# A change to a kernel

A Trainium2 kernel in raw Bass. Each change is traced through the code before it is run; then its result is given, and at the end why.

## The inputs

From the reference program:

~~~python
D_MODEL = 1024
BATCH = 1
SEQ = 256
DEPTH = 2
CTX_LEN = 256
GRID_W = 64
N_BRANCH = 3
BRANCH_W = D_MODEL // 2
RET_HEADS = 4
RET_DK = BRANCH_W // RET_HEADS
DIFF_HEADS = 4
DIFF_DV = BRANCH_W // DIFF_HEADS
DIFF_DQK = DIFF_DV // 2
MLP_GROUPS = 4
MLP_GW = BRANCH_W // MLP_GROUPS
CHUNK = 128
RET_CHUNK = 128
Q_BLOCK = 128
ROPE_BASE = 10000.0
EPS = 1e-6
KV_SIZES = (BRANCH_W, BRANCH_W, BRANCH_W, BRANCH_W)
REST_SIZES = (BRANCH_W,) * 7 + (N_BRANCH * D_MODEL,)
IN_SIZES = KV_SIZES + REST_SIZES
KV_COLS = 4 * BRANCH_W
IN_COLS = KV_COLS + 7 * BRANCH_W + N_BRANCH * D_MODEL
HEAD_DIM = 64
SB_HEADS = 8
FOX_HEADS = 8
DSA_HEADS = 8
DSA_KV_HEADS = 2
DSA_GROUP = DSA_HEADS // DSA_KV_HEADS
IDX_HEADS = 4
IDX_DIM = 64
BRANCH_WIDTH = SB_HEADS * HEAD_DIM
D_FF = 4 * D_MODEL
ROPE_THETA = 500000.0
ROT_DIM = HEAD_DIM // 4
TOPK_MAX = 256
NORM_EPS = 1e-6
COL_TOTAL = sum(COL_SIZES)
COL_SPLITS = tuple(sum(COL_SIZES[:i + 1]) for i in range(len(COL_SIZES) - 1))
def setup_inputs(seed=0):
    out = dict(first_inputs(seed))
    for name, value in second_inputs(seed + 1).items():
        if name != "x":
            out[name + "_2"] = value
    return out
def setup_inputs(seed=0):
    import zlib
    import numpy as np
    out = dict(_drawn_inputs(seed))
    spreads = {}
    factors = {'diff_lambda_k': 4.013, 'g_mix_2': 2.68, 'g_final_2': 2.712}
    for name, (base, spread) in spreads.items():
        noise = np.random.default_rng([zlib.crc32(name.encode()), seed]).standard_normal(out[name].shape)
        drawn = base * np.exp(spread * noise) if base else spread * noise
        out[name] = jnp.asarray(drawn.astype(out[name].dtype))
    for name, factor in factors.items():
        out[name] = (out[name] * factor).astype(out[name].dtype)
    return out
~~~

## The kernel

This version passes the check below. Parts that the changes do not touch are left out, as marked.

~~~python
import math
from contextlib import ExitStack, contextmanager
import numpy as np
import concourse.bass as bass
from concourse import mybir
F32, F32R, BF16, I32 = mybir.dt.float32, mybir.dt.float32r, mybir.dt.bfloat16, mybir.dt.int32
ACT, ALU, AX = mybir.ActivationFunctionType, mybir.AluOpType, mybir.AxisListType
P = 128
D = 1024
S = 256
TT = S // P
KT = D // P
CH = 512
SLAB_K = 2
MODZ, MODW, MODN = 8, 3, 256
SLOTS = 4
DEPTH = 2
W = 512
EPS = 1e-6
NEG = -1e30
TAKEN = -3e38
H1, DK1 = 4, 128
H2, DH = 8, 64
TOPK = min(256, S // 4)
FF = 4 * D
ROT = DH // 8
# ... lines 27 to 30 left out
QA, KA, VA, QB, KB, VB, FL, QC, KC, VC, QI, KI, WI, GL = np.cumsum(
# ... lines 32 to 37 left out
    def __call__(self, sem, n=1):
# ... lines 39 to 53 left out
def constants():
    p = np.arange(P)
    tok = np.arange(S, dtype=np.float32)
    rows, cols = (np.arange(S) // 64).astype(np.float32), (np.arange(S) % 64).astype(np.float32)
    def angles(dim):
        n = dim // 4
        inv = (np.float32(10000.0) ** (-np.arange(n, dtype=np.float32) / np.float32(n))).astype(np.float32)
        ang = np.concatenate([rows[:, None] * inv, cols[:, None] * inv], axis=-1)
        both = np.stack([np.cos(ang), np.sin(ang)], axis=1).astype(np.float32)
        return both.reshape(TT, P, 2, dim // 2).transpose(1, 0, 2, 3).reshape(P, -1)
    reach = np.stack([np.stack([S - 1 - tok, tok]), np.stack([tok + 1, S - tok])])
    reach = reach.reshape(2, 2, TT, P).transpose(3, 2, 0, 1).reshape(P, -1)
    later = (p[:, None] >= p[None, :]).astype(np.float32)
    upto = (np.arange(P)[:, None] <= np.arange(S)[None, :]).astype(np.float32)
    inv2 = (np.float32(500000.0) ** (-np.arange(0, 2 * ROT, 2, dtype=np.float32) / np.float32(2 * ROT)))
    pick = np.zeros((2, 2, 32, 2, 2), np.float32)
    for h in range(2):
# ... lines 71 to 79 stand in the diff
    dist = np.stack([np.where(f, i - j, 0), np.where(b, j - i, 0),
                     f * DK1 ** -0.5, b * DK1 ** -0.5], axis=1).astype(np.float32)
    head = np.zeros((P, NF, P), np.uint16)
    for h in range(NF):
        head[h:3 * PART:PART, h] = 0x3F80
    head = head.view(np.float32)
    half = np.stack([np.eye(P), np.where(p[None, :] > p[:, None], NEG, 0),
                     np.where(p[:, None] >= p[None, :], NEG, 0)], axis=1).astype(np.float32)
    return parts, dist.reshape(P, -1), head.reshape(P, -1), half.reshape(P, -1)
def packs(inp, parts, half):
    def by_part(a):
        return np.ascontiguousarray(a.reshape(-1, P).T)
    def spread(a):
        return np.tile(a.reshape(1, -1), (P, 1))
    cond = np.stack([by_part(inp["c"][0]), by_part(inp["c_ctx"])], axis=2).reshape(P, -1)
    small = [by_part(inp[k]) for k in ("b_mod", "g_pre", "g_post", "mlp_b_s", "g_mix_2", "g_mlp_2")]
    small += [spread(inp[k]) for k in ("ret_decay_logit", "b_forget_2")]
    stage = [half, spread(inp["diff_lambda_q"]), spread(inp["diff_lambda_k"])]
    return dict(cond=cond, small=np.concatenate(small, axis=1), stage=np.concatenate(stage, axis=1),
                const=np.concatenate(list(parts.values()), axis=1), pos=by_part(inp["positions_2"][0]))
def build(nc, g, out):
    sizes = {k: v.shape[1] for k, v in constants()[0].items()}
# ... lines 102 to 104 left out
    def sb(name, shape, dt=F32):
        size = int(np.prod(shape[1:])) * mybir.dt.size(dt)
# ... lines 107 to 110 left out
    with ExitStack() as ctx:
        def sem(name):
            return ctx.enter_context(nc.semaphore(name))
# ... lines 114 to 117 left out
        cx = sb("cx", [P, TT, D])
# ... lines 119 to 134 left out
        tT = sb("tT", [P, 4, H1, S])
        rtmp = sb("rtmp", [P, 4, W])
        stage = sb_at("stage", [P, 3 * P + 8 * DH], F32, place["rtmp"])
        dq = stage[:, 3 * P:3 * P + 4 * DH].rearrange("p (a n) -> p a n", a=4)
        dk = stage[:, 3 * P + 4 * DH:].rearrange("p (a n) -> p a n", a=4)
        decay = sb("decay", [P, H1, TT * S])
# ... lines 141 to 156 left out
        state = sb("state", [P, H1, 2, DK1])
        cdkT = sb("cdkT", [P, H1, S])
# ... lines 159 to 178 left out
        const = sb("const", [P, sum(sizes.values())])
        starts = np.cumsum([0, *sizes.values()]).tolist()
        cst = {k: const[:, at:at + n] for (k, n), at in zip(sizes.items(), starts)}
        half = sb("half", [P, 3, P], BF16)
        ident, later, every, upto = cst["ident"], cst["later"], cst["every"], cst["upto"]
        ident16, causal16, strict16 = half[:, 0], half[:, 1], half[:, 2]
        rope_r = cst["rope_r"].rearrange("p (t c n) -> p t c n", t=TT, c=2)
        rope_d = cst["rope_d"].rearrange("p (t c n) -> p t c n", t=TT, c=2)
        pick = cst["pick"].rearrange("p (h a) -> p h a", h=2)
        modw = sb("modw", [P, MODW, SLAB_K, CH])
        modrow = sb_at("modrow", [P, 4, MODN], F32, eb)
# ... lines 190 to 192 left out
        modG = sb("modG", [P, DEPTH, KT, 2])
        n_small = DEPTH * (24 + 8 + 8 + 4 + 8 + 8 + 8 + NF)
        small = sb("small", [P, n_small])
        sm_at = np.cumsum([0, DEPTH * 24, DEPTH * 8, DEPTH * 8, DEPTH * 4, DEPTH * 8, DEPTH * 8, DEPTH * 8]).tolist()
        bmodT = small[:, sm_at[0]:sm_at[1]].rearrange("p (l k) -> p l k", l=DEPTH)
        gpreT = small[:, sm_at[1]:sm_at[2]].rearrange("p (l k) -> p l k", l=DEPTH)
        gpostT = small[:, sm_at[2]:sm_at[3]].rearrange("p (l k) -> p l k", l=DEPTH)
        bs = small[:, sm_at[3]:sm_at[4]].rearrange("p (l a) -> p l a", l=DEPTH)
        gT = small[:, sm_at[4]:sm_at[6]].rearrange("p (a l k) -> p a l k", a=2, l=DEPTH)
        logits = small[:, sm_at[6]:sm_at[7]]
        bfg = small[:, sm_at[7]:].rearrange("p (l n) -> p l n", l=DEPTH)
# ... lines 204 to 208 left out
        lgt = sb("lgt", [P, 6, DEPTH * 8])
        lg = sb("lg", [P, DEPTH, 2, H1])
        reachv = sb("reachv", [P, 4, 2, H1])
        lam = sb("lam", [P, 4])
        nlam = sb("nlam", [P, DEPTH])
# ... lines 214 to 219 left out
        gate2 = [sb_at(f"gate2_{n}", [P, TT, CH], F32, at) for n, at in enumerate((
            zb + 33792, zb + 37888, tb + 25600, place["cx"], place["cx"] + 4096))] + [gate2_5]
        assert TT * GL * 4 <= 33792
        posi = sb("posi", [P, TT], I32)
        ang = sb("ang", [P, 4, TT, ROT])
        rope_2 = sb("rope_2", [P, TT, 2, ROT])
# ... lines 226 to 231 left out
        g_banks = ctx.enter_context(nc.psum_tensor("G", [P, 4, CH], F32))
        a_banks = ctx.enter_context(nc.psum_tensor("A", [P, 4, CH], F32))
        G = [g_banks[:, i] for i in range(4)]
        A = [a_banks[:, i] for i in range(4)]
# ... lines 236 to 238 left out
        HB_DOWN = [A[0], A[1], A[2], G[2]]
        PAIR = [a_banks[:, 0:2], g_banks[:, 2:4]]
        OUT = [A[2], A[3]]
# ... lines 242 to 247 stand in the diff
        mod_used, mod_copied = sem("mod_used"), sem("mod_copied")
        gate_ready = sem("gate_ready")
        gate_copied, squared = sem("gate_copied"), sem("squared")
# ... lines 251 to 255 left out
        lg_exp, lg_ready, lam_dot, lam_exp = sem("lg_exp"), sem("lg_ready"), sem("lam_dot"), sem("lam_exp")
        ang_ready, sin_ready = sem("ang_ready"), sem("sin_ready")
# ... lines 258 to 261 left out
        decay_exp, decay_built, reach_ready = (sem(n) for n in (
            "decay_exp", "decay_built", "reach_ready"))
        rms_ready, norm_ready, h_turned, h_high, h_split = (sem(n) for n in (
            "rms_ready", "norm_ready", "h_turned", "h_high", "h_split"))
# ... lines 266 to 285 left out
        sm_scores, sm_max, sm_exp, sm_turned, sm_copied = (sem(n) for n in (
            "sm_scores", "sm_max", "sm_exp", "sm_turned", "sm_copied"))
        sm_normed, heads_out = sem("sm_normed"), sem("heads_out")
# ... lines 289 to 295 stand in the diff
        assert TOPK == 8 * H2
        NARROW = (GL - FL - CH) // 2
        assert FL + CH + 2 * NARROW == GL and NARROW % 2 == 0
# ... lines 299 to 305 left out
        block = ctx.enter_context(nc.Block())
        @block.sync
        def _(sp):
            w = Tally(sp)
            def slab(mat, row, col, slot, n=CH):
                sp.wait_ge(lo_ready, w(lo_ready))
                src = mat[bass.ds(row, SLAB_K * P), bass.ds(col, n)].rearrange("(k p) n -> p k n", p=P)
                sp.dma_start(raw[:, slot, :, 0:n], src).then_inc(raw_full[slot], 16)
# ... lines 314 to 320 left out
            def mod_slab():
# ... lines 322 to 325 left out
                src = flat["w_mod"][l * D + q * SLAB_K * P:l * D + (q + 1) * SLAB_K * P, c * CH:(c + 1) * CH]
                src = src.rearrange("(k p) n -> p k n", p=P)
                if i < 4 * SLOTS:
                    if i >= MODZ:
                        sp.wait_ge(mod_used, w(mod_used))
                    sp.dma_start(modz[:, i % MODZ], src).then_inc(modz_full[i % MODZ], 16)
                else:
# ... lines 333 to 336 left out
                    sp.dma_start(modw[:, i % MODW], src).then_inc(modw_full[i % MODW], 16)
# ... lines 338 to 363 left out
            for l in range(DEPTH):
# ... lines 365 to 405 left out
        def _(act):
            w = Tally(act)
            def link(ins):
                ins.then_inc(act_step, 1)
                act.wait_ge(act_step, w(act_step))
# ... lines 411 to 447 left out
            def norm(src):
                for t in range(TT):
                    ins = act.activation(junk[:], src[:, t], ACT.Square, accum_out=ss[:, t:t + 1])
                    link(ins)
                act.activation(rms[:, 0:TT], ss[:, 0:TT], ACT.Sqrt, bias=eps[:], scale=1.0 / D).then_inc(rms_ready, 1)
            def turned_high(scale, shift, banks=HB, quarters=range(4), high=h_pairs[0]):
                for q in quarters:
                    act.wait_ge(h_turned, w(h_turned))
# ... lines 456 to 461 left out
                    ins.then_inc(h_high, 1)
# ... lines 463 to 476 left out
            def square_sum(src, t, n):
                part = ss[:, 2 * n + t:2 * n + t + 1]
                act.activation(junk[:, n * CH:(n + 1) * CH], src, ACT.Square, accum_out=part).then_inc(squared, 1)
# ... lines 480 to 490 left out
            def merge(more, in_first, final=False, beside=None, first=0, edge=None):
# ... lines 492 to 520 left out
                for n in range(D // CH):
                    act.wait_ge(weights_used, w(weights_used))
                    split(2 * n)
                    for t in range(TT):
# ... lines 525 to 535 stand in the diff
            def tables(l):
                at = 0
                for part in dist_parts[l]:
                    n = part.shape[1] * TT * S
                    act.dma_start(part[:].rearrange("p a n -> p (a n)"), g["k_dist"][:, at:at + n]).then_inc(tables_in, 16)
                    at += n
                act.dma_start(wsins[l][:], g["mlp_w_s"][l].rearrange("a i j -> i a j")).then_inc(tables_in, 16)
            def mod_copy(bank, dst):
                act.wait_ge(mod_used, w(mod_used, SLOTS))
                act.activation(dst, bank[:, 0:MODN], ACT.Copy).then_inc(mod_copied, 1)
            def setup_rest():
                act.wait_ge(lg_ready, w(lg_ready))
# ... lines 548 to 563 stand in the diff
                stream_high(n, range(4) if n == 0 else (2, 3))
# ... lines 565 to 570 stand in the diff
                    for h in heads:
                        if h >= 2:
                            act.wait_ge(decay_built, w(decay_built))
                        act.activation(e[:, h % 2, 0], dists[l][0], ACT.Exp, scale=lg[:, l, 0, h:h + 1])
                        act.activation(e[:, h % 2, 1], dists[l][1], ACT.Exp, scale=lg[:, l, 1, h:h + 1]).then_inc(decay_exp, 1)
                if is_x:
                    pass_by(0)
                else:
# ... lines 579 to 584 stand in the diff
                            ins = act.activation(reachv[:, a, d], lg[:, l, d], ACT.Exp,
                                                 scale=cst["reach"][:, 2 * a + d:2 * a + d + 1])
                    ins.then_inc(reach_ready, 1)
                heads_dst = [((cdkT[:] if a == 2 and not is_x else tT[:, a])[:, 2 * b:2 * b + 2], DH ** -0.5 if a == 3 else 1.0)
# ... lines 589 to 604 left out
                           .then_inc(turned_copied, 1)
                        stream_high(3, (s - 1,))
                ctx_values = [cdv[:, t] for t in range(TT)]
# ... lines 608 to 630 stand in the diff
                    for h in range(H1):
                        act.wait_ge(state_sum, w(state_sum))
                        act.activation(state[:, h].rearrange("p d n -> p (d n)"), A[h % 4][:, 0:2 * DK1], ACT.Copy,
                                       scale=DK1 ** -0.5).then_inc(state_copied, 1)
                if is_x:
                    pass_by(0)
                else:
# ... lines 638 to 643 stand in the diff
                    act.wait_ge(x_updated, w(x_updated))
                    norm(x)
                    copy_states()
                    decays((2, 3), l)
# ... lines 648 to 667 left out
                for i in range(2 * (H1 + 1)):
                    late_slab(i, late_dst, G[2:4])
                m = H1 * TT
                nk = 2 * S if is_x else S
                late = 2 * (H1 + 1)
                if n == 3:
                    act.wait_ge(decay_built, w(decay_built, 2))
                for i in range(m + 2):
                    if i >= 2:
# ... lines 677 to 679 left out
                        act.activation(rtmp[:, 2 + t, h * P:(h + 1) * P], G[i % 2][:, 0:P], ACT.Square,
                                       accum_out=ss[:, 8 + t * H1 + h:9 + t * H1 + h]).then_inc(diff_read, 1)
# ... lines 682 to 726 left out
                def beside_merge(u):
                    if u < 2:
                        sigmoid(1 + 2 * u)
                    if u == 2 and n == 0:
                        act.wait_ge(x_in, w(x_in, 16))
                    if u == 2 and n < 2:
                        norm(cx if is_x else x)
                    if u == 3 and n == 1:
                        reach(1)
                        act.wait_ge(tables_in, w(tables_in, 16 * N_TABLE[1]))
# ... lines 737 to 751 left out
            def layer(l):
# ... lines 753 to 820 left out
                norm(x)
                if l == DEPTH - 1:
# ... lines 823 to 857 left out
                for t in range(TT):
                    for n in range(D // CH):
                        if t == TT - 1:
                            act.wait_ge(weights_used, w(weights_used))
                            if l < DEPTH - 1:
                                split(2 * n)
                        act.wait_ge(ff_done, w(ff_done))
                        if l == DEPTH - 1:
# ... lines 866 to 869 left out
                if l < DEPTH - 1:
                    act.wait_ge(x_updated, w(x_updated, 2))
            for l in range(DEPTH):
                layer(l)
        @block.vector
        def _(dve):
            w = Tally(dve)
            def link(ins):
                ins.then_inc(dve_step, 1)
                dve.wait_ge(dve_step, w(dve_step))
            def norm(src):
                dve.wait_ge(rms_ready, w(rms_ready))
                link(dve.reciprocal(rstd[:, 0:TT], rms[:, 0:TT]))
                for t in range(TT):
                    dve.tensor_scalar(normed[:, t], src[:, t], rstd[:, t:t + 1], None, ALU.mult).then_inc(norm_ready, 1)
            def stream_low(n, quarters):
                a = 0 if PASSES[n][0] else 1
                turned_low(lambda k: modT[:, 1, k, a:a + 1], lambda k: modT[:, 0, k, a:a + 1], HB if n == 0 else HB_EDGE,
                           quarters, h_ctx_pairs if n == 2 else h_pairs)
# ... lines 889 to 903 stand in the diff
                    ins.then_inc(h_split, 1)
            def token_scale():
                dve.wait_ge(rms_ready, w(rms_ready))
                dve.reciprocal(rstd[:, 0:TT], rms[:, 0:TT]).then_inc(rstd_ready, 1)
            def gate_rows(bank, at, l):
                link(dve.tensor_tensor(modG[:, l], mod_ps(bank, KT, at), bmodT[:, l, 2 * KT:].unsqueeze(2).to_broadcast([P, KT, 2]), ALU.add))
# ... lines 910 to 912 left out
            def shift_scale(bank, l):
                link(dve.tensor_tensor(modT[:].rearrange("p c k a -> p (c k) a"), mod_ps(bank, 2 * KT),
                                       bmodT[:, l, 0:2 * KT].unsqueeze(2).to_broadcast([P, 2 * KT, 2]), ALU.add))
                return dve.scalar_tensor_tensor(modT[:, 1], modT[:, 1], 1.0, gpreT[:, l].unsqueeze(2).to_broadcast([P, KT, 2]),
                                                ALU.add, ALU.mult)
            def last_residual(src):
                for t in range(TT):
# ... lines 920 to 926 left out
                    link(dve.reciprocal(rstd[:, t:t + 1], rms[:, t:t + 1]))
                    for c in range(D // CH):
                        cols = slice(c * CH, (c + 1) * CH)
                        ins = dve.scalar_tensor_tensor(src[:, t, cols], G[2 * c + t][:], rstd[:, t:t + 1], src[:, t, cols],
                                                       ALU.mult, ALU.add)
                    ins.then_inc(x_updated, 1)
                w(out_projected, D // CH * TT)
            def residual(src):
# ... lines 935 to 941 left out
                link(dve.reciprocal(rstd[:, 0:TT], rms[:, 0:TT]))
                for c in range(D // CH):
                    for t, bank in enumerate((A[2 + c], A[c])):
                        cols = slice(c * CH, (c + 1) * CH)
                        ins = dve.scalar_tensor_tensor(src[:, t, cols], bank[:], rstd[:, t:t + 1], src[:, t, cols],
                                                       ALU.mult, ALU.add)
                ins.then_inc(x_updated, 1)
            def split_low(dst_hi, dst_lo, banks=A):
                for n, (hi, lo) in enumerate(zip(dst_hi, dst_lo)):
                    dve.wait_ge(split_hi, w(split_hi))
                    dve.tensor_tensor(lo, banks[n % len(banks)][:], hi.bitcast(F32), ALU.subtract).then_inc(split_lo, 1)
            def two_kt(buf, n=KT):
                return [buf[:, 2 * q:2 * q + 2, :].rearrange("p k s -> p (k s)") for q in range(n // 2)]
            def rotate(x1, x2, cos, sin, temps):
# ... lines 956 to 960 left out
                dve.tensor_tensor(x1, a, b, ALU.subtract)
                return dve.tensor_tensor(x2, c, d, ALU.add)
            def merge(gate, part, then_norm=None, direct=(), split=True, edge=None):
# ... lines 964 to 966 left out
                for u in range(6):
# ... lines 968 to 972 left out
                    for t in range(TT):
# ... lines 974 to 977 left out
                        else:
                            link(dve.tensor_tensor(bank[:], bank[:], gate(2 * b + n, t), ALU.mult))
                            dve.tensor_tensor(part(t, n), part(t, n), bank[:], ALU.add).then_inc(merged, 1)
                    if u == 3 and then_norm is not None:
                        norm(then_norm)
                    if u == 4:
                        split_low(two_kt(hhi)[0:2], two_kt(hlo)[0:2])
                split_low(two_kt(hhi)[2:4], two_kt(hlo)[2:4], A[2:4])
                if edge is not None:
                    edge()
# ... lines 988 to 1035 stand in the diff
                    shift_scale(A[0], l).then_inc(modT_ready, 1)
                    dve.wait_ge(modT_ready, w(modT_ready))
                def decays(heads, l):
                    for h in heads:
                        dve.wait_ge(decay_exp, w(decay_exp))
                        dve.tensor_tensor(e[:, h % 2, 0], e[:, h % 2, 0], dists[l][2], ALU.mult)
# ... lines 1042 to 1047 stand in the diff
                    decays((2, 3), l)
                def state_values():
                    dve.wait_ge(reach_ready, w(reach_ready))
                    for h in range(H1):
                        if h >= 2 and full:
                            dve.wait_ge(state_sum, w(state_sum))
                        for t in range(TT):
                            dst = e[:, h % 2, t] if full else z[:, h // 2, (RQ, DQ)[h % 2]:(RQ, DQ)[h % 2] + W].rearrange(
                                "p (t n) -> p t n", t=TT)[:, t]
                            for d in range(2):
                                ins = dve.tensor_scalar(dst[:, d * DK1:(d + 1) * DK1],
                                                        z[:, t, RV + h * DK1:RV + (h + 1) * DK1],
                                                        reachv[:, 2 * t, d, h:h + 1], None, ALU.mult)
                        ins.then_inc(state_v, 1)
                    dve.wait_ge(state_sum, w(state_sum, 2 if full else H1))
                if n == 2:
                    residual(x)
                    dve.wait_ge(evacuated, w(evacuated, 4 * TT))
                    state_values()
                    norm(x)
                    stream_low(3, (0, 1))
                    w(evacuated, 2 * TT)
# ... lines 1070 to 1080 stand in the diff
                                                             (DQ, 2 * H1, rope_d))):
                        v = z[:, :, col:col + W].rearrange("p t (h c n) -> p t h c n", h=heads, c=2)
                        for t in range(TT):
                            dve.wait_ge(rope_in, w(rope_in))
# ... lines 1085 to 1091 left out
                            dve.tensor_tensor(v[:, t, :, 0], x1, s2, ALU.subtract)
                            dve.tensor_tensor(v[:, t, :, 1], x2, s1, ALU.add).then_inc(rope_done, 1)
# ... lines 1094 to 1105 left out
                for i in range(H1 + 1):
                    if i < H1:
                        dve.wait_ge(ret_scores, w(ret_scores))
                        dve.tensor_tensor(e[:, i % 2, 0], A[i % 2][:], decay[:, i], ALU.mult).then_inc(ret_weights, 1)
                    if i >= 1:
                        h = i - 1
                        if is_x:
# ... lines 1113 to 1118 left out
                            for t in range(TT):
                                part = e[:, h % 2, 1, t * P:(t + 1) * P]
                                ins = dve.scalar_tensor_tensor(part, cross[:, t, 1], reachv[:, 2 * t + 1, 1, h:h + 1], part,
                                                               ALU.mult, ALU.add)
# ... lines 1123 to 1127 left out
                        if is_x:
                            part = e[:, h % 2, 1, 0:TT * P].rearrange("p (t n) -> p t n", t=TT)
                            dve.tensor_tensor(res, inner, part, ALU.add).then_inc(ret_read, 1)
                        else:
                            dve.tensor_copy(res, inner).then_inc(ret_read, 1)
                def squares(b, at):
                    ob = o[:, b].rearrange("p t (h n) -> p (t h) n", h=H1)
                    sq = rtmp[:].rearrange("p a n -> p (a n)")[:, 0:TT * W].rearrange("p (q n) -> p q n", q=TT * H1)
                    link(dve.tensor_tensor(sq, ob, ob, ALU.mult))
                    return dve.tensor_reduce(ss[:, at:at + 8], sq, AX.X, ALU.add)
                dve.wait_ge(ret_read, w(ret_read, H1))
                m = H1 * TT
                nk = 2 * S if is_x else S
                def mix(i):
                    dve.wait_ge(diff_exp, w(diff_exp))
                    link(dve.reciprocal(rsum[:, i % 2], sums[:, i % 2]))
                    dve.tensor_scalar(e[:, i % 2, 0, 0:nk], e[:, i % 2, 0, 0:nk], rsum[:, i % 2, 0:1], None, ALU.mult)
                    link(dve.tensor_tensor(rsum[:, i % 2, 1:2], rsum[:, i % 2, 1:2], nlam[:, l:l + 1], ALU.mult))
                    dve.scalar_tensor_tensor(e[:, i % 2, 0, 0:nk], e[:, i % 2, 1, 0:nk], rsum[:, i % 2, 1:2], e[:, i % 2, 0, 0:nk],
                                             ALU.mult, ALU.add).then_inc(diff_mixed, 1)
                for i in range(m + 1):
                    if i < m:
                        dve.wait_ge(diff_scores, w(diff_scores))
                        for b in range(2):
                            ins = dve.reduce_max(nmx[:, i % 2, b:b + 1], A[2 * (i % 2) + b][:, 0:nk], AX.X, negate=True)
# ... lines 1153 to 1163 left out
                    if i == 5:
                        dve.wait_ge(dev_ready, w(dev_ready))
                        link(dve.reciprocal(rstd[:, 0:TT], dev[:]))
                        for t in range(TT):
                            ins = dve.tensor_scalar(z[:, t, MV:MV + W], z[:, t, MV:MV + W], bag[:, t, 0:1], rstd[:, t:t + 1],
                                                    ALU.subtract, ALU.mult)
# ... lines 1170 to 1172 left out
                link(dve.reciprocal(rstd[:], rms[:]))
# ... lines 1174 to 1190 left out
                if n == 0:
                    dve.wait_ge(x_in, w(x_in, 16))
                merge(lambda c, t: z[:, t, GATE_HOMES[c]:GATE_HOMES[c] + W], lambda t, h: z[:, t, Y_HOMES[h]:Y_HOMES[h] + W],
                      (x, cx, None, None)[n], (5,), edge=(lambda: stream_low(n + 1, (0, 1))) if n < 2 else None)
                if n == 1:
                    dve.wait_ge(tables_in, w(tables_in, 16 * N_TABLE[1]))
# ... lines 1197 to 1201 left out
            dve.wait_ge(sin_ready, w(sin_ready))
            def layer(l):
# ... lines 1204 to 1243 left out
                dve.tensor_tensor(work[:, 0:P], work[:, 0:P], causal16, ALU.add).then_inc(idx_summed, 1)
# ... lines 1245 to 1260 left out
                dve.tensor_tensor(negc[2 * PART:], negr[2 * PART:], negm[2 * PART:], ALU.subtract).then_inc(cum_copied, 1)
# ... lines 1262 to 1301 left out
                def squared_low(j, high=uhi, low=ulo):
                    for n, (hi, lo) in enumerate(zip(two_kt(high, 4), two_kt(low, 4))):
                        dve.wait_ge(split_hi, w(split_hi))
                        dve.tensor_tensor(lo, UP[j % 2][n][:], hi.bitcast(F32), ALU.subtract).then_inc(split_lo, 1)
# ... lines 1306 to 1336 left out
        def _(pe):
# ... lines 1338 to 1388 left out
            def turn_tokens(src, banks, quarters):
                for q in quarters:
# ... lines 1391 to 1394 left out
                    ins.then_inc(h_turned, 1)
            def turn_by_token(src, banks):
                for t in range(TT):
                    pe.wait_ge(x_updated, w(x_updated))
                    for q in range(4):
# ... lines 1400 to 1402 left out
                        if t == TT - 1:
                            ins.then_inc(h_turned, 1)
# ... lines 1405 to 1440 left out
            def mod_turn(bank, at, src, last=True):
                for b in range(CH // P):
                    h, j = divmod(b, 2)
                    ins = pe.matmul(bank[:, at + 2 * b:at + 2 * b + 2], src[:, j * P:(j + 1) * P], pick[:, h],
                                    start=True, stop=True)
                if last:
                    ins.then_inc(mod_turned, 1)
# ... lines 1448 to 1464 left out
            def merge(ready, y, gate=None, late_bank=False, first=0, edge=None):
# ... lines 1466 to 1477 left out
                if gate is not None:
                    for c in range(D // CH):
                        for b in range(CH // P):
                            ins = pe.matmul(A[c][:, b * P:(b + 1) * P], gate[:, c * (CH // P) + b].to_broadcast([P, P]), ident,
# ... lines 1482 to 1496 left out
            pe.wait_ge(lo_ready, w(lo_ready, SLOTS))
            for n, (is_x, l, full) in enumerate(PASSES):
                if n == 0:
# ... lines 1500 to 1513 stand in the diff
                if n < 3:
                    pe.sem_inc(evacuated, 2 * TT)
                h = h_ctx_pairs if n == 2 else h_pairs
# ... lines 1517 to 1524 left out
                def turn_ws():
                    pe.wait_ge(tables_in, w(tables_in, 16 * N_TABLE[l]))
                    for b in range(4):
                        ins = pe.transpose(A[0][:, b * P:(b + 1) * P], wsins[l][:, b], ident)
                    ins.then_inc(ws_turned, 1)
                if n == 0:
                    turn_ws()
                    for c in range(2):
                        pe.wait_ge(mod_copied, w(mod_copied))
                        mod_turn(A[1], 8 * c, moddrop[:, c], c == 1)
                def sum_states():
                    for h in range(H1):
                        pe.wait_ge(state_v, w(state_v))
                        for t in range(TT):
                            values = e[:, h % 2, t, 0:2 * DK1] if full else z[:, h // 2, (RQ, DQ)[h % 2]:(RQ, DQ)[h % 2] + W].rearrange(
                                "p (t n) -> p t n", t=TT)[:, t]
                            ins = pe.matmul(A[h][:, 0:2 * DK1], z[:, t, RK + h * DK1:RK + (h + 1) * DK1],
                                            values, start=t == 0, stop=t == TT - 1)
                        ins.then_inc(state_sum, 1)
                def turn_group(bank, blocks):
                    for b, (c, h) in enumerate(blocks):
                        for t in range(TT):
                            ins = pe.transpose(bank[:, b * S + t * P:b * S + (t + 1) * P], z[:, t, c + h * P:c + (h + 1) * P], ident)
# ... lines 1548 to 1553 left out
                def beside_values(c, s):
                    if c == 2:
# ... lines 1556 to 1558 left out
                        if s == 0 and n == 1:
                            pe.wait_ge(mod_copied, w(mod_copied, 2))
# ... lines 1561 to 1564 left out
                if n == 2:
# ... lines 1566 to 1569 left out
                    for s in range(SLOTS):
                        slab(G[2:4], *h, s)
                        if s == 0:
                            pe.wait_ge(state_copied, w(state_copied, H1))
# ... lines 1574 to 1583 left out
                elif is_x:
                    for c in range(4):
# ... lines 1586 to 1589 left out
                        for s in range(SLOTS):
# ... lines 1591 to 1594 left out
                            if n == 1 and c == 2 and s == 1:
                                for b in range(6):
                                    mod_turn(A[2], 8 * b, modkept[b], b == 5)
                else:
                    for c in range(4):
                        pe.wait_ge(evacuated, w(evacuated, TT))
                        if c >= 2:
                            pe.wait_ge(mod_copied, w(mod_copied))
# ... lines 1603 to 1608 left out
                if n == 0:
                    pe.wait_ge(mod_copied, w(mod_copied, 2))
                rkT, rqT, dkT, dqT = (tT[:, a] for a in range(4))
                pe.wait_ge(turned_copied, w(turned_copied, 2))
                if n == 0:
                    sum_states()
                    pe.wait_ge(state_copied, w(state_copied, H1))
# ... lines 1616 to 1863 left out
def kernel(**inputs):
# ... lines 1865 to 1867 left out
    parts, dist, head, half = constants()
# ... lines 1869 to 1876 left out
~~~

## The check

Each version is built for the chip and then run in the instruction-level simulator with its race detector on. The run must end, and the outputs must be finite and agree with the reference within bounds. A version can fail by a data race, a semaphore race, a deadlock, NaN or inf, wrong values, a read of memory that it has not written, or a refusal by the build. The simulator fills memory that was never written with NaN and refuses most reads of bytes that still belong to an earlier tile.

## Change 1, to the kernel above

~~~diff
--- before.py
+++ after.py
@@ -71,9 +71,9 @@
         for a in range(2):
             pick[h, :, a, h, a] = 1
     parts = dict(
-        ident=np.eye(P, dtype=np.float32), rope_r=angles(DK1), rope_d=angles(DH), reach=reach,
+        ident=np.eye(P, dtype=np.float32), pick=pick.reshape(P, -1), rope_r=angles(DK1), rope_d=angles(DH), reach=reach,
         later=-later, every=-np.ones((P, P), np.float32), upto=-upto,
-        inv2=np.tile(inv2.astype(np.float32), (P, 1)), pick=pick.reshape(P, -1))
+        inv2=np.tile(inv2.astype(np.float32), (P, 1)))
     j = np.arange(S).reshape(TT, P).T[:, :, None]
     i = np.arange(S)[None, None, :]
     f, b = i >= j, j >= i
@@ -242,6 +242,7 @@
         UP = [[G[0], G[1]], [A[0], A[1]]]
         DOWN = [[A[2], A[3]], [G[2], G[3]]]
         cond_in, consts_in, params_in, ctx_in, x_in = (sem(n) for n in ("cond_in", "consts_in", "params_in", "ctx_in", "x_in"))
+        ident_in = sem("ident_in")
         tables_in, gains_in, final_in = sem("tables_in"), sem("gains_in"), sem("final_in")
         modz_full = [sem(f"modz_full{i}") for i in range(MODZ)]
         modw_full = [sem(f"modw_full{i}") for i in range(MODW)]
@@ -289,7 +290,8 @@
         ff_relu, ff_sq, ff_done, out_ready, out_stored = (sem(n) for n in (
             "ff_relu", "ff_sq", "ff_done", "out_ready", "out_stored"))
         PASSES = [(False, 0, True), (True, 0, True), (False, 1, False), (True, 1, True)]
-        N_CONST, N_PARAM, N_TABLE = 2, 2, (2, 3)
+        N_CONST, N_TABLE = 3, (2, 3)
+        N_FIRST = sizes["ident"] + sizes["pick"]
         LAYER_SLABS = 15 * SLOTS + 12 + 8 + 8 * 8
         slabs = 3 * (17 * SLOTS + 12 + 8) + 4 * SLOTS + DEPTH * LAYER_SLABS
         assert slabs % SLOTS == 0
@@ -525,11 +527,9 @@
                         act.wait_ge(projected, w(projected))
                         act.activation(oproj[:, t, n * CH:(n + 1) * CH], G[2 * n + t][:], ACT.Copy).then_inc(out_evacuated, 1)
                     split(2 * n + 1)
-            act.dma_start(const[:], g["p_const"]).then_inc(consts_in, 16)
-            act.dma_start(stage[:], g["p_stage"]).then_inc(consts_in, 16)
+            act.dma_start(cx[:], g["ctx"][0].rearrange("(t p) d -> p t d", p=P)).then_inc(ctx_in, 16)
+            act.dma_start(const[:, 0:N_FIRST], g["p_const"][:, 0:N_FIRST]).then_inc(ident_in, 16)
             act.dma_start(small[:], g["p_small"]).then_inc(params_in, 16)
-            act.dma_start(posi[:], g["p_pos"]).then_inc(params_in, 16)
-            act.dma_start(cx[:], g["ctx"][0].rearrange("(t p) d -> p t d", p=P)).then_inc(ctx_in, 16)
             act.wait_ge(eps_set, w(eps_set, 3))
             act.wait_ge(cond_in, w(cond_in, 16))
             act.activation(cond[:, :, 0:2], cT[:], ACT.Silu).then_inc(silu_c, 1)
@@ -548,16 +548,12 @@
                 act.activation(lgt[:, 2], lgt[:, 1], ACT.Exp, scale=-1.0).then_inc(lg_exp, 1)
                 act.wait_ge(lam_dot, w(lam_dot))
                 act.activation(lam[:], lam[:], ACT.Exp).then_inc(lam_exp, 1)
-                act.wait_ge(ctx_in, w(ctx_in, 16))
-                norm(cx)
             for n, (is_x, l, full) in enumerate(PASSES):
                 if n == 0:
-                    setup_rest()
+                    act.wait_ge(ctx_in, w(ctx_in, 16))
+                    norm(cx)
                     for c in range(4):
                         mod_copy((A[0], A[1], G[0], G[1])[c], modrow[:, c])
-                        if c == 2:
-                            tables(l)
-                            act.dma_start(x[:], g["x"][0].rearrange("(t p) d -> p t d", p=P)).then_inc(x_in, 16)
                     split(0)
                     split(1)
                     act.wait_ge(modT_ready, w(modT_ready))
@@ -565,6 +561,11 @@
                 if n == 0:
                     split(2)
                     split(3)
+                    act.dma_start(const[:, N_FIRST:], g["p_const"][:, N_FIRST:]).then_inc(consts_in, 16)
+                    act.dma_start(stage[:], g["p_stage"]).then_inc(consts_in, 16)
+                    act.dma_start(posi[:], g["p_pos"]).then_inc(consts_in, 16)
+                    tables(l)
+                    act.dma_start(x[:], g["x"][0].rearrange("(t p) d -> p t d", p=P)).then_inc(x_in, 16)
                 if n in (1, 2):
                     norm(oproj)
                 def decays(heads, l):
@@ -579,6 +580,7 @@
                     evacuate(0, columns(z, RK), ACT.Copy)
                 if n == 0:
                     mod_copy(A[2], moddrop[:, 0])
+                    setup_rest()
                 def reach(l):
                     for a in range(4):
                         for d in range(2):
@@ -608,23 +610,16 @@
                 def copy_ws():
                     act.wait_ge(ws_turned, w(ws_turned))
                     act.activation(wsT[:].rearrange("p a i -> p (a i)"), A[0][:], ACT.Copy).then_inc(wsT_ready, 1)
-                if n == 0:
-                    act.wait_ge(lg_ready, w(lg_ready))
-                    act.wait_ge(tables_in, w(tables_in, 16 * N_TABLE[l]))
-                    decays((0, 1), l)
                 if is_x:
                     pass_by(1)
                 else:
                     evacuate(1, columns(z, RQ if full else RV), ACT.Copy)
                 if n == 0:
                     mod_copy(A[3], moddrop[:, 1])
-                    decays((2, 3), l)
-                    act.wait_ge(decay_built, w(decay_built, 2))
-                    reach(l)
                     copy_ws()
-                    act.wait_ge(ang_ready, w(ang_ready))
-                    act.activation(rope_2[:, :, 0, :], ang[:, 3], ACT.Sin)
-                    act.activation(rope_2[:, :, 1, :], ang[:, 2], ACT.Sin).then_inc(sin_ready, 1)
+                    act.wait_ge(lg_ready, w(lg_ready))
+                    act.wait_ge(tables_in, w(tables_in, 16 * N_TABLE[l]))
+                    decays((0, 1), l)
                 if n == 1:
                     act.wait_ge(x_updated, w(x_updated))
                 def copy_states():
@@ -638,6 +633,12 @@
                     evacuate(0, columns(z, DKc), ACT.Copy)
                 if n == 0:
                     mod_copy(A[2], modkept[0])
+                    decays((2, 3), l)
+                    act.wait_ge(decay_built, w(decay_built, 2))
+                    reach(l)
+                    act.wait_ge(ang_ready, w(ang_ready))
+                    act.activation(rope_2[:, :, 0, :], ang[:, 3], ACT.Sin)
+                    act.activation(rope_2[:, :, 1, :], ang[:, 2], ACT.Sin).then_inc(sin_ready, 1)
                 if n == 1:
                     mod_copy(A[0], modkept[4])
                 if n == 2:
@@ -889,15 +890,17 @@
             def turned_low(scale, shift, banks=HB, quarters=range(4), pairs=h_pairs):
                 for q in quarters:
                     high, low = pairs[0][q], pairs[1][q]
-                    dve.wait_ge(h_high, w(h_high))
                     parts = [(k, banks[q][:, (k % 2) * S:(k % 2 + 1) * S]) for k in range(2 * q, 2 * q + 2)]
                     if shift is not None:
+                        dve.wait_ge(h_turned, w(h_turned))
                         for k, part in parts:
                             ins = dve.tensor_scalar(hfull[:, k], part, scale(k), shift(k), ALU.mult, ALU.add)
                         link(ins)
+                        dve.wait_ge(h_high, w(h_high))
                         both = slice(2 * q, 2 * q + 2)
                         ins = dve.tensor_tensor(low, hfull[:, both], high.bitcast(F32), ALU.subtract)
                     else:
+                        dve.wait_ge(h_high, w(h_high))
                         for k, part in parts:
                             ins = dve.scalar_tensor_tensor(low[:, k % 2], part, scale(k), high[:, k % 2].bitcast(F32),
                                                            ALU.mult, ALU.subtract)
@@ -988,48 +991,49 @@
             dve.memset(eps[:], EPS).then_inc(eps_set, 1)
             dve.memset(one[:], 1.0).then_inc(eps_set, 1)
             dve.memset(cond[:], 0.0).then_inc(eps_set, 1)
-            dve.wait_ge(params_in, w(params_in, 16 * N_PARAM))
-            dve.wait_ge(consts_in, w(consts_in, 16 * N_CONST))
-            dve.tensor_copy(half[:].rearrange("p a n -> p (a n)"), stage[:, 0:3 * P])
-            link(dve.tensor_copy(lgt[:, 0], logits))
-            dve.scalar_tensor_tensor(lgt[:, 1], lgt[:, 0], -1.0, lgt[:, 0], ALU.mult, ALU.max).then_inc(lg_ready, 1)
-            link(dve.tensor_tensor(dq, dq, dk, ALU.mult))
-            dve.tensor_reduce(lam[:], dq, AX.X, ALU.add).then_inc(lam_dot, 1)
-            dve.wait_ge(lg_exp, w(lg_exp))
-            u, den, t1, t2_, acc = lgt[:, 2], lgt[:, 3], lgt[:, 4], lgt[:, 5], lgt[:, 3]
-            link(dve.tensor_scalar(den, u, 2.0, None, ALU.add))
-            link(dve.reciprocal(den, den))
-            link(dve.tensor_tensor(t1, u, den, ALU.mult))
-            link(dve.tensor_tensor(t2_, t1, t1, ALU.mult))
-            link(dve.tensor_scalar(acc, t2_, 2.0 / 19, None, ALU.mult))
-            for n in range(17, 1, -2):
-                link(dve.scalar_tensor_tensor(acc, acc, 2.0 / n, t2_, ALU.add, ALU.mult))
-            link(dve.scalar_tensor_tensor(acc, acc, 2.0, t1, ALU.add, ALU.mult))
-            link(dve.tensor_scalar(t1, lgt[:, 0], 0.0, None, ALU.min))
-            dve.tensor_tensor(lg[:].rearrange("p l d h -> p (l d h)"), t1, acc, ALU.subtract).then_inc(lg_ready, 1)
-            dve.wait_ge(lam_exp, w(lam_exp))
-            for l in range(DEPTH):
-                start = 0.8 - 0.6 * math.exp(-0.3 * l)
-                link(dve.tensor_tensor(nlam[:, l:l + 1], lam[:, 2 * l + 1:2 * l + 2], lam[:, 2 * l:2 * l + 1], ALU.subtract))
-                link(dve.tensor_scalar(nlam[:, l:l + 1], nlam[:, l:l + 1], -start, None, ALU.add))
-            pos = ang[:, 0, :, 0]
-            link(dve.tensor_copy(pos, posi[:]))
-            for t in range(TT):
-                ins = dve.tensor_scalar(ang[:, 1, t], cst["inv2"], ang[:, 0, t, 0:1], None, ALU.mult)
-            link(ins)
-            big = 1.5 * 2.0 ** 23
-            link(dve.tensor_scalar(ang[:, 3], ang[:, 1], 1.0 / (2 * math.pi), big, ALU.mult, ALU.add))
-            link(dve.tensor_scalar(ang[:, 3], ang[:, 3], big, None, ALU.subtract))
-            turn = [6.28125, 0.00193500518798828125, 2 * math.pi - 6.28125 - 0.00193500518798828125]
-            src = ang[:, 1]
-            for c in turn:
-                link(dve.scalar_tensor_tensor(ang[:, 2], ang[:, 3], -c, src, ALU.mult, ALU.add))
-                src = ang[:, 2]
-            link(dve.tensor_scalar(ang[:, 2], ang[:, 2], math.pi, -math.pi, ALU.min, ALU.max))
-            link(dve.scalar_tensor_tensor(ang[:, 3], ang[:, 2], -1.0, ang[:, 2], ALU.mult, ALU.max))
-            dve.tensor_scalar(ang[:, 3], ang[:, 3], -1.0, math.pi / 2, ALU.mult, ALU.add).then_inc(ang_ready, 1)
+            def setup():
+                dve.wait_ge(consts_in, w(consts_in, 16 * N_CONST))
+                dve.tensor_copy(half[:].rearrange("p a n -> p (a n)"), stage[:, 0:3 * P])
+                link(dve.tensor_copy(lgt[:, 0], logits))
+                dve.scalar_tensor_tensor(lgt[:, 1], lgt[:, 0], -1.0, lgt[:, 0], ALU.mult, ALU.max).then_inc(lg_ready, 1)
+                link(dve.tensor_tensor(dq, dq, dk, ALU.mult))
+                dve.tensor_reduce(lam[:], dq, AX.X, ALU.add).then_inc(lam_dot, 1)
+                dve.wait_ge(lg_exp, w(lg_exp))
+                u, den, t1, t2_, acc = lgt[:, 2], lgt[:, 3], lgt[:, 4], lgt[:, 5], lgt[:, 3]
+                link(dve.tensor_scalar(den, u, 2.0, None, ALU.add))
+                link(dve.reciprocal(den, den))
+                link(dve.tensor_tensor(t1, u, den, ALU.mult))
+                link(dve.tensor_tensor(t2_, t1, t1, ALU.mult))
+                link(dve.tensor_scalar(acc, t2_, 2.0 / 19, None, ALU.mult))
+                for n in range(17, 1, -2):
+                    link(dve.scalar_tensor_tensor(acc, acc, 2.0 / n, t2_, ALU.add, ALU.mult))
+                link(dve.scalar_tensor_tensor(acc, acc, 2.0, t1, ALU.add, ALU.mult))
+                link(dve.tensor_scalar(t1, lgt[:, 0], 0.0, None, ALU.min))
+                dve.tensor_tensor(lg[:].rearrange("p l d h -> p (l d h)"), t1, acc, ALU.subtract).then_inc(lg_ready, 1)
+                dve.wait_ge(lam_exp, w(lam_exp))
+                for l in range(DEPTH):
+                    start = 0.8 - 0.6 * math.exp(-0.3 * l)
+                    link(dve.tensor_tensor(nlam[:, l:l + 1], lam[:, 2 * l + 1:2 * l + 2], lam[:, 2 * l:2 * l + 1], ALU.subtract))
+                    link(dve.tensor_scalar(nlam[:, l:l + 1], nlam[:, l:l + 1], -start, None, ALU.add))
+                pos = ang[:, 0, :, 0]
+                link(dve.tensor_copy(pos, posi[:]))
+                for t in range(TT):
+                    ins = dve.tensor_scalar(ang[:, 1, t], cst["inv2"], ang[:, 0, t, 0:1], None, ALU.mult)
+                link(ins)
+                big = 1.5 * 2.0 ** 23
+                link(dve.tensor_scalar(ang[:, 3], ang[:, 1], 1.0 / (2 * math.pi), big, ALU.mult, ALU.add))
+                link(dve.tensor_scalar(ang[:, 3], ang[:, 3], big, None, ALU.subtract))
+                turn = [6.28125, 0.00193500518798828125, 2 * math.pi - 6.28125 - 0.00193500518798828125]
+                src = ang[:, 1]
+                for c in turn:
+                    link(dve.scalar_tensor_tensor(ang[:, 2], ang[:, 3], -c, src, ALU.mult, ALU.add))
+                    src = ang[:, 2]
+                link(dve.tensor_scalar(ang[:, 2], ang[:, 2], math.pi, -math.pi, ALU.min, ALU.max))
+                link(dve.scalar_tensor_tensor(ang[:, 3], ang[:, 2], -1.0, ang[:, 2], ALU.mult, ALU.max))
+                dve.tensor_scalar(ang[:, 3], ang[:, 3], -1.0, math.pi / 2, ALU.mult, ALU.add).then_inc(ang_ready, 1)
             dve.wait_ge(ctx_in, w(ctx_in, 16))
             norm(cx)
+            dve.wait_ge(params_in, w(params_in, 16))
             for n, (is_x, l, full) in enumerate(PASSES):
                 if n == 0:
                     dve.wait_ge(mod_turned, w(mod_turned))
@@ -1042,6 +1046,8 @@
                         link(dve.tensor_tensor(e[:, h % 2, 1], e[:, h % 2, 1], dists[l][3], ALU.mult))
                         dve.tensor_tensor(decay[:, h], e[:, h % 2, 0], e[:, h % 2, 1], ALU.add).then_inc(decay_built, 1)
                 stream_low(n, range(4) if n == 0 else (2, 3))
+                if n == 0:
+                    setup()
                 if n == 1:
                     residual(cx)
                 if n == 3:
@@ -1070,11 +1076,11 @@
                     continue
                 if n == 0:
                     dve.wait_ge(tables_in, w(tables_in, 16 * N_TABLE[l]))
-                    decays(range(H1), l)
-                if n == 0:
+                    decays((0, 1), l)
                     dve.wait_ge(mod_turned, w(mod_turned))
                     gate_rows(A[1], 0, l).then_inc(gate_ready, 1)
                     dve.wait_ge(gate_ready, w(gate_ready))
+                    decays((2, 3), l)
                 dve.wait_ge(evacuated, w(evacuated, 2 * TT if n < 3 else 0))
                 if is_x:
                     for c, (col, heads, table) in enumerate(((RK, H1, rope_r), (RQ, H1, rope_r), (DKc, 2 * H1, rope_d),
@@ -1500,14 +1506,17 @@
                     pe.wait_ge(silu_c, w(silu_c))
                     for c in range(4):
                         if c == 3:
-                            pe.wait_ge(consts_in, w(consts_in, 16 * N_CONST))
                             pe.wait_ge(norm_ready, w(norm_ready, TT))
                             turn_tokens(normed, HB, range(4))
                         for s in range(SLOTS):
                             mod_slab((A[0], A[1], G[0], G[1])[c])
-                    for c in range(4):
-                        pe.wait_ge(mod_copied, w(mod_copied))
-                        mod_turn(A[0], 8 * c, modrow[:, c], c == 3)
+                            if c >= 1 and s == 1:
+                                if c == 1:
+                                    pe.wait_ge(ident_in, w(ident_in, 16))
+                                pe.wait_ge(mod_copied, w(mod_copied))
+                                mod_turn(A[0], 8 * (c - 1), modrow[:, c - 1], False)
+                    pe.wait_ge(mod_copied, w(mod_copied))
+                    mod_turn(A[0], 8 * 3, modrow[:, 3])
                 else:
                     pe.wait_ge(h_split, w(h_split, 2))
                     turn_tokens(normed, HB_EDGE, (2, 3))
~~~

### Trace

1. Hunks in order.
 - `parts`: `pick` moves behind `ident`; the column starts of `const` shift.
 - New semaphore `ident_in`. `N_CONST` becomes 3, `N_PARAM` goes, and `N_FIRST` is the width of ident plus pick.
 - ACT head: order is ctx, the first part of `const`, `small`; the rest of `const`, `stage` and `posi` leave.
 - ACT `setup_rest` loses `norm(cx)`, which moves before the mod copies. `tables`, the x load and the late loads follow `split(3)`. `setup_rest`, the decays, `reach` and the sines move later.
 - DVE `turned_low`: with a shift it waits on `h_turned` before `tensor_scalar`, and on `h_high` only afterwards.
 - DVE setup becomes `setup()`, called after `stream_low(0)`. `params_in` is awaited at 16. Decays split in pairs around `gate_rows`.
 - PE: the `consts_in` wait goes. Three `mod_turn` calls into A[0] enter the slab loop, and the fourth follows it.

2. Does the constant layout still agree? `sizes` and `packs` both iterate `constants()[0]`. `starts` begins ident at 0 and pick right after it, so `const[:, 0:N_FIRST]` covers exactly the operands of `turn_tokens` and `mod_turn`. The second DMA starts at `N_FIRST`, so the two do not overlap.

3. Semaphore totals. `consts_in` gets three DMAs of 16, and DVE waits for 48. `params_in` gets one, and the DVE wait is 16. `ident_in` gets 16, and PE waits for 16. All are full counts, so no partial DMA completion meets them. Unprinted users of these names cannot be examined.

4. Do readers of late constants still have an order? `cst["reach"]` is read by ACT in `reach(0)`. Before that ACT waits `lg_ready` twice, in `setup_rest` and before `decays((0, 1), l)`, and DVE increments it after its `consts_in` wait. `cst["inv2"]` and `posi` are read inside `setup()` after the same wait. `logits` lies in `small`, awaited before the pass loop; the gate biases and `gpreT` are read after that point too. `ident` and `pick` on PE are awaited at c=1, s=1, before the first `mod_turn` there and before `turn_tokens` at c=3.

5. PE mod loop by hand. At c=0 four slabs go into A[0]. At c=1, s=0 and s=1 go into A[1]; then PE waits `mod_copied` 1. ACT's first `mod_copy` waits `mod_used` for four slabs, already issued, after `norm(cx)`, which needs only ctx and eps. So there is no cycle. `mod_turn(A[0], 0, ...)` follows the copy out of A[0]. At c=2 count 2 releases row 1 at column 8; at c=3 count 3 releases row 2 at column 16; the tail takes count 4 and column 24. The total stays four.

6. Can those starts damage the open accumulation? The PSUM page says a first matmul clears bits in its own bank and quadrants. The open groups are in A[1], G[0] and G[1]; the turns write A[0]. Each turn is made of complete `start=True, stop=True` matmuls, and clearing bits does not clear data. Only the last turn increments `mod_turned`, and matmuls complete in order, so DVE reads all 32 columns after it.

7. Deadlock in the moved setup? ACT does `stream_high(0)`, the loads, `evacuate(0)`, `mod_copy(A[2])`, then waits `lg_ready`. DVE reaches `setup()` after `stream_low(0)`, which needs `h_high`, already produced. `setup()` waits `lg_exp` and then `lam_exp`; ACT supplies both after DVE supplies `lg_ready` and `lam_dot`. The chain runs forward. Next, ACT `copy_ws` needs PE's `turn_ws`, whose `tables_in` DMAs were issued after `split(3)`. The slab code just before `turn_ws` is left out.

8. Decay counts. ACT's `decays((0, 1))` writes both e slots. DVE makes `decay_built` 1 and 2, then waits `mod_turned`. PE gets there with the two `mod_copied` counts, both issued by ACT before its decays. DVE goes on to heads 2 and 3. ACT waits counts 1 and 2 for slots 0 and 1, then 4 before `reach`. The counts close, and the sines follow `ang_ready` from `setup()`.

9. Does DVE's new `h_turned` tally keep pace? `stream_low` takes four quarters for n=0, then (0,1) at an edge and (2,3) in the pass, the pattern of ACT's calls that are printed. Calls with no shift skip the tally, which matters only if a shifted call follows them. The printed passes all use a shift; the calls inside `layer` are left out.

10. What now orders DVE's first read of `banks[q]` against ACT's? On the PE side, `h_turned` is incremented when the transposes into quarter q are complete. ACT does `act.wait_ge(h_turned, w(h_turned))`, then its activations make `high` from that quarter and end in `ins.then_inc(h_high, 1)`. DVE formerly did `dve.wait_ge(h_high, ...)` before touching the bank, so ACT's read was finished.

11. In the new text DVE waits the same `h_turned` count and immediately runs `tensor_scalar(hfull[:, k], part, ...)`, with `part` = `banks[q][:, (k % 2) * S:...]`. For q=0 these are columns 0–255 and 256–511 of HB[0]: 512 fp32, one whole 2 KiB bank on 128 partitions. ACT is released on this bank by the same event. The `h_high` wait comes only after both DVE reads, so nothing separates the engines. For q=1, q=2 and q=3 it is again the same.

12. Is a pair of reads harmless? As a byte hazard, yes. As a bank access, no: the Trainium skill's PSUM page says ScalarE and VectorE reading one bank and quadrant together raise a collision, even on disjoint columns, and return wrong data. The body of ACT's `turned_high` is partly left out, but `high` must come from the turned bank, since `low` is `hfull` minus `high`. Whether the simulator's detector treats two reads as a conflict is not settled by the printed lines.

13. The same form returns in `stream_low(n + 1, (0, 1))` at the edges and in (2,3) of later passes, on HB_EDGE. Reuse of the banks by PE stays closed: `h_split` follows the `h_high` wait, hence both reads.

14. Late `stage` DMA into the bytes of `rtmp`: printed uses of `rtmp` lie in retention and differential work, after `setup()` has read it. `hfull`'s placement is not printed, so its earlier write cannot be tested for aliasing.

15. Weighing: counts, constants and the moved setup close. The one line left open is DVE's `tensor_scalar` on `banks[q]`, concurrent with ACT's read of that bank from the first quarter of pass 0. The forecast is a PSUM bank conflict reported there. The doubt is that a detector indifferent to two reads would let the version pass.

Verdict before the run: it fails with a data race (chance of passing: 42 in 100).

### Result

The version failed with a data race.

~~~text
PsumBankConflict: PSUM bank conflict (core 0): DVE READ(A) and the earlier Activation READ(A) both use PSUM bank 6, partitions 0-31, and nothing orders them: the earlier instruction is Activation instruction #14 and engine DVE is only synchronized with Activation instructions through #11.
Prior Instruction I-1455 : ACT Activation wait:S[h_turned]>=1 out=[dt.float32r@hhi_67_set:[[2048, 128], [1, 256]]] in=[dt.float32@A_set+1024:[[2048, 128], [1, 256]], dt.float32@modT_106_set+1:[[32, 128], [1, 1]], dt.float32@modT_106_set+17:[[32, 128], [1, 1]], 0] func=ActivationFunctionType.Identity 
Current Instruction I-4552 : DVE TensorScalarPtr wait:S[h_turned]>=1 out=[dt.float32@hfull_77_set:[[2048, 128], [1, 256]]] in=[dt.float32@A_set+1024:[[2048, 128], [1, 256]], dt.float32@modT_106_set+17:[[32, 128], [1, 1]], dt.float32@modT_106_set+1:[[32, 128], [1, 1]]] op0=AluOpType.mult reverse0=False op1=AluOpType.add reverse1=False apply_transpose=False is_tensor_scalar_addr=False is_scalar_tensor_tensor=False is_tensor_tensor_scan=False negate_second_output=False 
~~~

## Trying a fix

Step 11 found this: Activation I-1455 and DVE I-4552 both wait only for `h_turned` 1 and read `A_set+1024`, PSUM bank 6. The repair must put DVE's `h_high` wait before its `tensor_scalar` reads; in `turned_low` this also cures the edge calls.

~~~diff
--- before.py
+++ after.py
@@ -893,9 +893,8 @@
                     parts = [(k, banks[q][:, (k % 2) * S:(k % 2 + 1) * S]) for k in range(2 * q, 2 * q + 2)]
                     if shift is not None:
-                        dve.wait_ge(h_turned, w(h_turned))
+                        dve.wait_ge(h_high, w(h_high))
                         for k, part in parts:
                             ins = dve.tensor_scalar(hfull[:, k], part, scale(k), shift(k), ALU.mult, ALU.add)
                         link(ins)
-                        dve.wait_ge(h_high, w(h_high))
                         both = slice(2 * q, 2 * q + 2)
                         ins = dve.tensor_tensor(low, hfull[:, both], high.bitcast(F32), ALU.subtract)
~~~

ACT raises `h_high` after its reads of a quarter, and DVE now waits for that count before its first read, so both engines are ordered on each bank. Each quarter still takes one `h_high` count, and ACT needs nothing from DVE within the quarter. The remaining risk is a second fault in the moved setup, the late constants or the early turns into A[0], which the first conflict may have hidden. Chance of passing: 84 in 100.

The patched version passed the check.

The run confirms that the bank conflict is gone and that no second fault shows in the simulator; the patched version was not run on a chip. The patch cures the fault. It gives up one part of the change: DVE's `tensor_scalar` reads of a quarter no longer overlap ACT's. That ACT raises `h_high` after its reads rests partly on the left-out lines of `turned_high`. The other hunks passed together, so none is proven alone.

## Why change 1 failed

The rule that decides the case comes from the Trainium skill's PSUM page: two engines may not use one bank and quadrant at once, reads included. The page measures ScalarE read with VectorE read raising `PSUM_COLLISION` and returning mostly wrong data, so a chip would be harmed where the reads overlap. Before the change, the `h_high` wait at the head of each quarter protected the pair.

The trace in hindsight. The forecast was right. Steps 10 to 12 decided it, and they hold. Step 12's doubt, whether the detector "treats two reads as a conflict", is settled by the message: it does. Step 12's inference that `high` comes from the turned bank, made over left-out lines, is confirmed by the operands of the ACT instruction in the message.

Steps 3, 7, 9 and 14 rest partly on left-out lines. The patched version keeps everything else in the change, so the moved setup, the interleaved `mod_turn` calls and the split constant load pass the check together.

To carry over. When a change makes a VectorE read of PSUM start on the producer's semaphore instead of the other reader's, check whether ScalarE reads the same bank with nothing that orders the two; reads of one bank and quadrant by two different engines also need an order.
